# A change to a kernel

A Trainium2 kernel in raw Bass. Each change is traced through the code before it is run; then its result is given, and at the end why.

## The inputs

From the reference program:

~~~python
D_MODEL = 1024
BATCH = 1
SEQ = 256
DEPTH = 2
HEAD_DIM = 64
CONV_CH = D_MODEL // 4
FOX_HEADS = (D_MODEL // 4) // HEAD_DIM
DIL_HEADS = (D_MODEL // 2) // HEAD_DIM
FOX_W = FOX_HEADS * HEAD_DIM
DIL_W = DIL_HEADS * HEAD_DIM
CONV_K = 31
DIL_CONFIGS = ((128, 1), (512, 4), (2048, 16))
BLK = 128
ROPE_THETA = 10000.0
D_FF = 2816
ALPHA = (2 * DEPTH) ** 0.25
BETA = (8 * DEPTH) ** -0.25
LN_EPS = 1e-5
FORGET_BIAS_CENTER = 3.0
IN_WIDTHS = (CONV_CH, CONV_CH, FOX_W, FOX_W, FOX_W, FOX_HEADS, DIL_W, DIL_W, DIL_W)
IN_COLS = sum(IN_WIDTHS)
SPLIT_POINTS = tuple(int(v) for v in np.cumsum(IN_WIDTHS)[:-1])
kernel_name = "hymba_style_conv_fox_dilated_deepnorm"
_drawn_inputs = setup_inputs
def setup_inputs(seed: int = 0) -> dict:
    key = jax.random.key(seed)
    ks = jax.random.split(key, 12)
    f32 = jnp.float32
    x = jax.random.normal(ks[0], (BATCH, SEQ, D_MODEL), f32)
    w_in = jax.random.normal(ks[1], (DEPTH, D_MODEL, IN_COLS), f32) * D_MODEL ** -0.5
    w_o = jax.random.normal(ks[2], (DEPTH, D_MODEL, D_MODEL), f32) * (D_MODEL ** -0.5) * BETA
    forget_bias = FORGET_BIAS_CENTER + 0.5 * jax.random.normal(ks[3], (DEPTH, FOX_HEADS), f32)
    conv_w = jax.random.normal(ks[4], (DEPTH, CONV_K, CONV_CH), f32) * CONV_K ** -0.5
    conv_b = 0.02 * jax.random.normal(ks[5], (DEPTH, CONV_CH), f32)
    conv_ln_g = 1.0 + 0.02 * jax.random.normal(ks[6], (DEPTH, CONV_CH), f32)
    conv_ln_b = 0.02 * jax.random.normal(ks[7], (DEPTH, CONV_CH), f32)
    ffn_w_in = jax.random.normal(ks[8], (DEPTH, 2, D_MODEL, 2 * D_FF), f32) * D_MODEL ** -0.5
    ffn_w_out = jax.random.normal(ks[9], (DEPTH, 2, D_FF, D_MODEL), f32) * (D_FF ** -0.5) * BETA
    ln_g = 1.0 + 0.02 * jax.random.normal(ks[10], (DEPTH, 3, D_MODEL), f32)
    ln_b = 0.02 * jax.random.normal(ks[11], (DEPTH, 3, D_MODEL), f32)
    return {"x": x, "w_in": w_in, "w_o": w_o, "forget_bias": forget_bias,
            "conv_w": conv_w, "conv_b": conv_b, "conv_ln_g": conv_ln_g,
            "conv_ln_b": conv_ln_b, "ffn_w_in": ffn_w_in, "ffn_w_out": ffn_w_out,
            "ln_g": ln_g, "ln_b": ln_b}
def setup_inputs(seed=0):
    import zlib
    import numpy as np
    out = dict(_drawn_inputs(seed))
    spreads = {}
    factors = {'conv_b': 8.0, 'conv_ln_g': 22.221, 'conv_ln_b': 22.446, 'forget_bias': 26.488}
    for name, (base, spread) in spreads.items():
        noise = np.random.default_rng([zlib.crc32(name.encode()), seed]).standard_normal(out[name].shape)
        drawn = base * np.exp(spread * noise) if base else spread * noise
        out[name] = __import__('jax').numpy.asarray(drawn.astype(out[name].dtype))
    for name, factor in factors.items():
        out[name] = (out[name] * factor).astype(out[name].dtype)
    return out
~~~

## The kernel

This version passes the check below. Parts that the changes do not touch are left out, as marked.

~~~python
from contextlib import ExitStack
import numpy as np
import concourse.bass as bass
from concourse import mybir
F32 = mybir.dt.float32
F32R = mybir.dt.float32r
ALU = mybir.AluOpType
ACT = mybir.ActivationFunctionType
AX = mybir.AxisListType
P = 128
SEQ, D, DEPTH = 256, 1024, 2
T = SEQ // P
KT = D // P
BANK = 512
HALVES = D // BANK
HD = 64
CONV_CH, FOX_H, DIL_H, CONV_K = 256, 4, 8, 31
CB = CONV_CH // P
D_FF = 2816
CHUNK = 256
NCH = D_FF // CHUNK
ALPHA = (2 * DEPTH) ** 0.25
SCALE = (0.5, 1.0, 0.5)
EPS = 1e-5
MASKED = -(2.0 ** 100)
# ... lines 26 to 28 left out
FVF = FOX_H * HD + FOX_H
# ... lines 30 to 33 left out
BASE = {0: 0, 1: FFN_UNITS, 2: FFN_UNITS + MIX_UNITS}
UNITS = 2 * FFN_UNITS + MIX_UNITS
RING = 3
UNIT = 4 * BANK
SLOT = KT * FVF
assert UNITS % RING == 0 and all(b % RING == 0 for b in BASE.values()) and SLOT >= UNIT
# ... lines 40 to 42 left out
HEADS = DIL_H + FOX_H
# ... lines 44 to 62 left out
CAUSAL = 3 * P
# ... lines 64 to 71 left out
assert sum(len(r) for r in TAPS_AT.values()) == CONV_K - 1
def consts_array():
# ... lines 74 to 82 stand in the diff
    dil = np.where(count > 0, np.log(np.maximum(count, 1)), MASKED).astype(np.float32)
    fox = np.where(causal, 0.0, MASKED).astype(np.float32)
    def tri(m):
        return np.concatenate([m[0:P, 0:P], m[P:, :]], axis=1)
    le = (np.arange(P)[:, None] <= np.arange(P)[None, :]).astype(np.float32)
    eye = np.eye(P, dtype=np.float32)
    parts = [eye, le, np.ones((P, P), np.float32), -tri(dil), -tri(fox), cos, sgn]
    return np.concatenate([np.ascontiguousarray(p, np.float32) for p in parts], axis=1)
def trunk(nc, x, w_in, w_o, ffn_in, ffn_out, ln_gb, conv_wb, rows, consts, out):
    with ExitStack() as ctx:
        def sb(name, shape, dt=F32):
            return ctx.enter_context(nc.sbuf_tensor(name, shape, dt))
        def sem(name):
            return ctx.enter_context(nc.semaphore(name))
        raw = sb("raw", [P, RING, SLOT])
        w_hi = sb("w_hi", [P, RING, SLOT], F32R)
        w_lo = sb("w_lo", [P, RING, SLOT], F32R)
        xn = sb("xn", [P, T, D])
        xT = sb("xT", [P, KT, 2, SEQ], F32R)
        xT_hi, xT_lo = xT[:, :, 0, :], xT[:, :, 1, :]
        yT_hi = sb("yT_hi", [P, KT, SEQ], F32R)
        yT_lo = sb("yT_lo", [P, KT, SEQ], F32R)
# ... lines 105 to 113 left out
        masked = sb("masked", [P, 2, CAUSAL])
# ... lines 115 to 120 left out
        conv_u = sb("conv_u", [P, T, CONV_CH])
        uT = sb("uT", [P, CB, CONV_K - 1 + SEQ])
# ... lines 123 to 131 stand in the diff
        fqT = sb("fqT", [P, FOX_H // 2, SEQ])
        fkT = sb("fkT", [P, FOX_H // 2, SEQ])
        fv = sb("fv", [P, T, FOX_H * HD])
# ... lines 135 to 138 left out
        sums = sb("sums", [GROWS, SEQ], F32R)
        pick = sb("pick", [GROWS, FOX_H, P], F32R)
        prob = sb("prob", [P, 4, CAUSAL])
        probT = sb("probT", [P, 2, CAUSAL])
        negmax = sb("negmax", [P, 2, T])
        den = sb("den", [P, 2, T])
        rden = sb("rden", [P, 2, T])
# ... lines 146 to 157 stand in the diff
        per = {}
        def counted(name, n):
            s = sem(name)
            per[name] = n
            return s
        raw_loaded = [counted(f"raw_loaded{i}", 32 * UNITS // RING) for i in range(RING)]
# ... lines 164 to 167 left out
        unit_used = counted("unit_used", UNITS)
# ... lines 169 to 189 left out
        gb_loaded = counted("gb_loaded", 3 * 16)
        small_loaded = counted("small_loaded", 32)
# ... lines 192 to 199 stand in the diff
        lf_ready = counted("lf_ready", 2)
        fe_ready = counted("fe_ready", 1)
        fl_ready = counted("fl_ready", 2)
        sums_psum = counted("sums_psum", 1)
        sums_hi_done = counted("sums_hi_done", 1)
        sums_ready = counted("sums_ready", 1)
# ... lines 206 to 213 stand in the diff
        cln_ready = counted("cln_ready", T)
        ya_ready = counted("ya_ready", 1)
# ... lines 216 to 238 left out
        def count(s, l, k):
            return l * per[s.name] + k
        def unit_count(l, u):
            return l * UNITS + u + 1
        def slot_load(l, u_static, c=0):
            return (l * (UNITS // RING) + u_static // RING + c + 1 - (u_static % RING < 2)) * 32
        block = ctx.enter_context(nc.Block())
        @block.sync
        def _(eng):
# ... lines 248 to 257 left out
            def load_ffn_in(l, w, u_static, u, half, c):
                wait_slot(l, u)
                s = u_static % RING
                for g in range(2):
                    dst = raw[:, s, 0:UNIT].rearrange("p (k g n) -> p k g n", k=4, g=2)[:, :, g, :]
                    src = ffn_in_v[bass.ds(2 * l + w, 1), g, :, 4 * half:4 * half + 4, bass.ds(c * CHUNK, CHUNK)]
                    eng.dma_start(dst, src.rearrange("a p k n -> (a p) k n")).then_inc(raw_loaded[s], 16)
            def load_ffn_out(l, w, u_static, u, c):
                wait_slot(l, u)
                s = u_static % RING
                for j in range(2):
                    dst = raw[:, s, 0:UNIT].rearrange("p (k n) -> p k n", k=2)[:, j, :]
                    src = ffn_out_v[bass.ds(2 * l + w, 1), :, bass.ds(2 * c + j, 1), :]
                    eng.dma_start(dst, src.rearrange("a p k n -> (a p) (k n)")).then_inc(raw_loaded[s], 16)
            def load_gb(l, j):
                wait_apart(xn_ready, count(xn_ready, l, 4 * j + 4))
                eng.dma_start(gb[:, :, :].rearrange("p a n -> p (a n)"),
                              ln_gb_v[bass.ds(3 * l + j, 1), :].broadcast_to([P, 2 * D])).then_inc(gb_loaded, 16)
# ... lines 276 to 286 left out
            def load_unit(l, u, view, source):
                wait_slot(l, BASE[1] + u)
                k = source.shape[1] // 2
                for j in range(2):
                    eng.dma_start(view[:, j * k:j * k + k, :], source[:, j * k:j * k + k, :])\
                       .then_inc(raw_loaded[u % RING], 16)
# ... lines 293 to 312 left out
            def load_x(t):
                for h in range(HALVES):
                    cols = slice(h * BANK, (h + 1) * BANK)
                    eng.dma_start(xn[:, t, cols], x[t * P:(t + 1) * P, cols]).then_inc(x_loaded[2 * t + h], 16)
            def load_pieces(u):
                src = ffn_in[0, 0].rearrange("(k p) (g n) -> p k g n", p=P, g=2)
                for k in range(4):
                    dst = raw[:, u, k * BANK:(k + 1) * BANK].rearrange("p (g n) -> p g n", g=2)
                    eng.dma_start(dst, src[:, 4 * u + k, :, 0:CHUNK]).then_inc(piece_loaded[4 * u + k], 16)
# ... lines 322 to 334 left out
        def _(eng):
            def wait_unit(l, u):
                eng.wait_ge(lo_done, unit_count(l, u) + RING)
# ... lines 338 to 340 left out
            def transposes(dst, blocks, last_unit=None):
                for n, blk in enumerate(blocks):
                    m = eng.transpose(dst[:, n * P:(n + 1) * P], blk, ident)
                    if n == 0:
                        frees(m, last_unit)
                return m
            def stage_x(l, j, t, halves=range(HALVES)):
                for h in halves:
# ... lines 349 to 352 left out
                    transposes(bank[2 + h], blocks, unit_used if t == 0 and h == 1 else None).then_inc(xT_psum, 1)
# ... lines 354 to 366 left out
            def project(dst, slot, half, t, width=BANK, kts=4, last_unit=None, parts=("hi", "lo"),
                        ks=None, onto=False):
                wh = w_hi[:, slot, 0:kts * width].rearrange("p (k n) -> p k n", k=kts)
                wl = w_lo[:, slot, 0:kts * width].rearrange("p (k n) -> p k n", k=kts)
                tok = slice(t * P, (t + 1) * P)
                for k in ks or range(kts):
                    kk = kts * half + k
                    if "hi" in parts:
                        m = eng.matmul(dst, xT_hi[:, kk, tok], wh[:, k, :], start=kk == 0 and not onto, stop=False,
                                       skip_group_check=onto)
                        if k == 0:
                            frees(m, last_unit)
                        m = eng.matmul(dst, xT_hi[:, kk, tok], wl[:, k, :], start=False, stop=False,
                                       skip_group_check=onto)
                    if "lo" in parts:
                        m = eng.matmul(dst, xT_lo[:, kk, tok], wh[:, k, :], start=False, stop=kk == KT - 1,
                                       skip_group_check=onto)
                return m
# ... lines 385 to 390 left out
            def out_product(slot, aT, t, ends=None, last_unit=None, halves=range(HALVES), ks=range(2)):
# ... lines 392 to 395 left out
                for h in halves:
                    dst, cols = ybank[2 * t + h][:, :], slice(h * BANK, (h + 1) * BANK)
# ... lines 398 to 413 left out
            def gate_up_T(slot, half, j, last_unit=None):
                wh = w_hi[:, slot, 0:UNIT].rearrange("p (k g n) -> p k g n", k=4, g=2)
                wl = w_lo[:, slot, 0:UNIT].rearrange("p (k g n) -> p k g n", k=4, g=2)
                cols = slice(j * P, (j + 1) * P)
                for g in range(2):
                    dst = bank[2 + j][:, g * SEQ:(g + 1) * SEQ]
# ... lines 420 to 430 left out
            def gate_up_wide(slot, half, j):
                wh = w_hi[:, slot, 0:UNIT].rearrange("p (k g n) -> p k g n", k=4, g=2)
                wl = w_lo[:, slot, 0:UNIT].rearrange("p (k g n) -> p k g n", k=4, g=2)
                cols = slice(j * P, (j + 1) * P)
                for g in range(2):
                    dst = bank[2 * j + g]
# ... lines 437 to 448 left out
            def pieces(u, t):
                tok = slice(t * P, (t + 1) * P)
                for k in range(4):
                    kk, cols = 4 * u + k, slice(k * BANK, (k + 1) * BANK)
# ... lines 453 to 457 left out
                    wait_piece(piece_lo, lo_done, u, k, RING)
# ... lines 459 to 461 left out
            def first_pieces():
# ... lines 463 to 465 left out
                m.then_inc(unit_used, 1)
                for t in range(T):
                    pieces(1, t).then_inc(gu_done, 1)
            def ffn(l, w):
# ... lines 470 to 473 left out
                for t in range(T if l + w > 0 else 0):
# ... lines 475 to 481 left out
                    else:
                        m.then_inc(unit_used, 1)
                    eng.wait_ge(xT_ready, count(xT_ready, l, 8 * w + 2 * t + 2))
                    project(bank[t][:, :], s[1], 1, t).then_inc(gu_done, 1)
                def gate_up(c, last_unit=None):
                    if last_unit is None:
                        eng.wait_ge(h_ready, count(h_ready, l, f * T + c * T))
                    wait_unit(l, b + 3 * c - 1)
                    if last_unit is not None:
                        gate_up_T(s[2], 0, 0, last_unit)
                        gate_up_T(s[2], 0, 1).then_inc(unit_used, 1)
                        hidden_T(l, w)
                    else:
                        gate_up_wide(s[2], 0, 0)
                        gate_up_wide(s[2], 0, 1).then_inc(unit_used, 1)
                    wait_unit(l, b + 3 * c)
                    for j in range(2):
                        m = gate_up_T(s[0], 1, j) if last_unit is not None else gate_up_wide(s[0], 1, j)
# ... lines 500 to 502 left out
                def chunk(c, last_unit=None):
                    gate_up(c, last_unit)
                    if last_unit is not None:
                        eng.wait_ge(sum_begun, count(sum_begun, l, 8 * w + T * HALVES))
                    out_product(s[1], hT[0], 0, last_unit=unit_used)
                    out_product(s[1], hT[0], 1).then_inc(unit_used, 1)
                chunk(1, unit_used)
# ... lines 510 to 512 left out
                out_product(s[1], hT[0], 0, last_unit=unit_used)
                out_product(s[1], hT[0], 1, halves=(0,))
# ... lines 515 to 517 left out
                out_product(s[1], hT[0], 1, halves=(1,)).then_inc(unit_used, 1)
                out_product(s[2], hT[1], 1, ends=y_done, halves=(0,))
                last_products(s[2], hT[1], l + w, 1 - w)
            def scores(l, s):
# ... lines 522 to 524 left out
                    eng.wait_ge(fz_ready, count(fz_ready, l, T))
                elif SLOTS[s - 1][0] == "pair":
                    eng.wait_ge(mx_ready, count(mx_ready, l, 2 * SLOTS[s - 1][1] + 2))
# ... lines 528 to 534 stand in the diff
                        m = eng.matmul(bank[i][:, cols], qs[r, n, t * P:(t + 1) * P], ks[r, n, 0:keys], start=t == 0,
                                       stop=t == 1 and not fox, skip_group_check=True)
                        if s == t == i == 0:
                            frees(m, unit_used)
                        if t == 1 and not fox:
                            m.then_inc(s_done, 1)
                if fox:
                    eng.wait_ge(sums_ready, count(sums_ready, l, 1))
                    eng.wait_ge(pick_ready, 1)
                for i in range(2 if fox else 0):
                    lhs = pick[:, 2 * n + i, :]
                    eng.matmul(bank[i][:, 0:P], lhs, sums[:, 0:P], start=False, stop=False, skip_group_check=True)
                    eng.matmul(bank[i][:, P:CAUSAL], lhs, sums[:, :], start=False, stop=True,
# ... lines 548 to 554 stand in the diff
                           skip_group_check=True).then_inc(sums_psum, 1)
            def conv_out_T(l):
                eng.wait_ge(mx_ready, count(mx_ready, l, HEADS))
# ... lines 558 to 564 left out
                    .then_inc(yaT_psum, 1)
            def probs_T(l, p, i):
                h = 2 * p + i
# ... lines 568 to 573 stand in the diff
                if p > 0:
                    eng.wait_ge(y_ready, count(y_ready, l, p))
                else:
                    eng.wait_ge(sums_ready, count(sums_ready, l, 1))
                if p >= DIL_H // 2:
                    v, n = fv, 2 * p - DIL_H
                else:
                    eng.wait_ge(cv_ready, count(cv_ready, l, T))
                    v, n = cv, 2 * p
                for t, (cols, toks) in enumerate(((slice(0, SEQ), slice(0, SEQ)), (slice(SEQ, CAUSAL), slice(P, SEQ)))):
                    for i in range(2):
# ... lines 585 to 594 stand in the diff
                                   skip_group_check=True)
                    if k == 0:
                        frees(e, last_unit)
                    eng.matmul(dst, wh[:, k, cols], xT_lo[:, kk, :], start=False, stop=False, skip_group_check=True)
                    e = eng.matmul(dst, wl[:, k, cols], xT_hi[:, kk, :], start=False, stop=kk == KT - 1,
                                   skip_group_check=True)
                return e
            def fill(l, u, t, half):
                s, part = u % RING, (u, t, half)
# ... lines 604 to 606 left out
                if u in (9, 10):
                    m = project_T(s, u - 9, 2 * t + half)
                    if u == 10 and half == 1:
                        m.then_inc(proj_done, 1)
                    elif last:
                        m.then_inc(unit_used, 1)
                else:
# ... lines 614 to 618 left out
                    if u == 11 and half == 0:
# ... lines 620 to 622 left out
                    if (u, t, half) == (14, T - 1, 1):
                        last_products(s, yT, l, 2)
                        return
                    m = out_product(s, yT, t, ends=y_done if u == 14 else None, halves=(half,),
# ... lines 627 to 641 stand in the diff
                    if t > 0:
                        stage_x(l, 1, t)
# ... lines 644 to 646 left out
                    if t == T - 1:
                        m.then_inc(unit_used, 1)
                    else:
# ... lines 650 to 679 stand in the diff
                        scores(l, s)
                    groups = FILL[s]
# ... lines 682 to 695 left out
            eng.sem_inc(unit_used, RING - 1)
# ... lines 697 to 703 left out
        def _(eng):
            def split_hi(l, b, u, c=0):
                s = (b + u) % RING
                width = SLOT if b == BASE[1] and u == 6 and isinstance(c, int) else UNIT
                eng.wait_ge(raw_loaded[s], slot_load(l, b + u, c))
                eng.wait_ge(unit_used, unit_count(l, b + u + 3 * c))
                eng.activation(w_hi[:, s, 0:width], raw[:, s, 0:width], ACT.Copy).then_inc(hi_done, 1)
            def pieces_hi(u):
                for k in range(4):
                    cols = slice(k * BANK, (k + 1) * BANK)
                    eng.wait_ge(piece_loaded[4 * u + k], 16)
                    eng.activation(w_hi[:, u, cols], raw[:, u, cols], ACT.Copy)\
                       .then_inc(piece_hi if k < 3 else hi_done, 1)
            def stage_hi(l, j, tiles):
                for t in tiles:
                    for h in range(HALVES):
                        eng.wait_ge(xT_psum, count(xT_psum, l, 4 * j + 2 * t + h + 1))
                        eng.activation(xT_hi[:, 4 * h:4 * h + 4, t * P:(t + 1) * P],
                                       bank[2 + h][:, :].rearrange("p (k n) -> p k n", k=4), ACT.Copy)\
# ... lines 723 to 729 stand in the diff
                    eng.wait_ge(sum_open, 1)
                for h in range(HALVES):
                    eng.wait_ge(xn_ready, count(xn_ready, l, 4 * j + 2 * t + h + 1))
                    eng.activation(ybank[2 * t + h][:, :], xn[:, t, h * BANK:(h + 1) * BANK], ACT.Copy,
                                   scale=ALPHA / SCALE[j]).then_inc(sum_begun, 1)
# ... lines 735 to 737 left out
            def halves_out(l, w, f, c, j):
                eng.wait_ge(gu_done, count(gu_done, l, f * T + j + 1 + c * T))
                eng.wait_ge(h_ready, count(h_ready, l, f * T + c * T))
                eng.activation(gate[:, j, :], bank[2 * j][:, 0:SEQ], ACT.Copy).then_inc(gate_copied, 1)
                eng.wait_ge(hT_ready, count(hT_ready, l, f + c))
                eng.activation(hid[:, j, :], bank[2 * j + 1][:, 0:SEQ], ACT.Copy).then_inc(up_copied, 1)
# ... lines 744 to 746 left out
            def hidden_hi_first(l, w):
                eng.wait_ge(hT_psum, count(hT_psum, l, w + 1))
                eng.activation(hT[0][0], bank[0][:, :].rearrange("p (k n) -> p k n", k=2), ACT.Copy)\
                   .then_inc(hT_hi_done, 1)
            def hidden_hi(l, b, f, c, buf=0):
                eng.wait_ge(h_ready, count(h_ready, l, (f + 1) * T + c * T))
                if buf == 0:
                    eng.wait_ge(unit_used, unit_count(l, b + 3 * c + 1 + RING))
                eng.activation(hT[buf][0], hid[:, :, :], ACT.Copy).then_inc(hT_hi_done, 1)
# ... lines 756 to 795 left out
            def mixer(l):
# ... lines 797 to 800 left out
                for t in range(T):
                    eng.wait_ge(proj_done, count(proj_done, l, t + 1))
                    eng.activation(egate[:, t, :], bank[t][:, CONV_CH:2 * CONV_CH], ACT.Sigmoid)\
                       .then_inc(egate_ready, 1)
                    split_hi(l, b, 3 + t)
# ... lines 806 to 822 stand in the diff
                    eng.activation(fv[:, t, :], bank[t][:, 0:FOX_H * HD], ACT.Copy).then_inc(fv_ready, 1)
                split_hi(l, b, 9)
                eng.wait_ge(fe_ready, count(fe_ready, l, 1))
# ... lines 826 to 833 stand in the diff
                    eng.activation(cv[:, t, :], ybank[2 + t][:, :], ACT.Copy).then_inc(cv_ready, 1)
                def probs_out(p, i):
                    eng.wait_ge(pT_psum, count(pT_psum, l, 2 * p + i + 1))
                    eng.activation(probT[:, i, :], bank[2][:, 0:CAUSAL], ACT.Copy).then_inc(pT_ready, 1)
                def exponent(p, i):
                    h = 2 * p + i
                    eng.wait_ge(mx_ready, count(mx_ready, l, h + 1))
                    for t, cols in enumerate((slice(0, P), slice(P, CAUSAL))):
                        e = eng.activation(prob[:, h % 4, cols], masked[:, i, cols], ACT.Exp, scale=-1.0,
                                           bias=negmax[:, i, t:t + 1], accum_out=den[:, i, t:t + 1])
                    e.then_inc(exp_done, 1)
                for s in range(STEPS):
# ... lines 846 to 852 left out
                    if s == 0:
                        eng.wait_ge(sums_psum, count(sums_psum, l, 1))
                        eng.activation(sums[:, :], bank[3][0:GROWS, 0:SEQ], ACT.Copy).then_inc(sums_hi_done, 1)
                    if lagged:
                        probs_out(SLOTS[s - 1][1], 1)
# ... lines 858 to 864 stand in the diff
                        split_hi(l, b, HI_AT[s])
                    if lagged:
                        pair = SLOTS[s - 1][1]
                        eng.wait_ge(pv_done, count(pv_done, l, pair + 1))
                        eng.activation(yT_hi[:, Y_KT[pair], :], bank[3][:, 0:SEQ], ACT.Copy).then_inc(y_hi_done, 1)
# ... lines 870 to 875 left out
                    if s == CONV_SLOT + 1:
                        eng.wait_ge(yaT_psum, count(yaT_psum, l, 1))
                        eng.activation(yT_hi[:, 0:CB, :], bank[2][:, :].rearrange("p (k n) -> p k n", k=CB), ACT.Copy)\
# ... lines 879 to 888 left out
        def _(eng):
            def split_lo(l, b, u, c=0):
                s = (b + u) % RING
                width = SLOT if b == BASE[1] and u == 6 and isinstance(c, int) else UNIT
                eng.wait_ge(hi_done, count(hi_done, l, b + u + 1 + 3 * c))
                eng.tensor_tensor(w_lo[:, s, 0:width], raw[:, s, 0:width], w_hi[:, s, 0:width].bitcast(F32),
                                  ALU.subtract).then_inc(lo_done, 1)
            def pieces_lo(u):
                for k in range(4):
                    cols = slice(k * BANK, (k + 1) * BANK)
# ... lines 899 to 902 left out
                    eng.tensor_tensor(w_lo[:, u, cols], raw[:, u, cols], w_hi[:, u, cols].bitcast(F32), ALU.subtract)\
                       .then_inc(piece_lo if k < 3 else lo_done, 1)
            def stage_lo(l, j, t):
                for h in range(HALVES):
                    eng.wait_ge(xT_hi_done, count(xT_hi_done, l, 4 * j + 2 * t + h + 1))
                    part = (slice(None), slice(4 * h, 4 * h + 4), slice(t * P, (t + 1) * P))
# ... lines 909 to 918 left out
            def layer_norm(l, j, next_unit):
                def step(t, k):
                    return count(ln_step, l, 5 * (T * j + t) + k)
                for t in range(T):
                    for h in range(HALVES):
                        eng.wait_ge(y_done, count(y_done, l, HALVES * (T * j + t) + h + 1))
                        eng.bn_stats(stats[:, t, h, :], ybank[2 * t + h][:, :]).then_inc(ln_step, 1)
# ... lines 926 to 932 left out
                    for h in range(HALVES):
                        cols = slice(h * BANK, (h + 1) * BANK)
                        eng.scalar_tensor_tensor(xn[:, t, cols], ybank[2 * t + h][:, :], mv[:, t, 0:1], gb[:, 0, cols],
                                                 ALU.subtract, ALU.mult).then_inc(ln_step, 1)
                    eng.wait_ge(rstd_ready, count(rstd_ready, l, RSTD_AT[j] + t + 1))
                    for h in range(HALVES):
                        cols = slice(h * BANK, (h + 1) * BANK)
                        eng.wait_ge(ln_step, step(t, 4 + h))
                        eng.scalar_tensor_tensor(xn[:, t, cols], xn[:, t, cols], rstd[:, t:t + 1], gb[:, 1, cols],
                                                 ALU.mult, ALU.add).then_inc(xn_ready, 1)
                    if next_unit is not None:
# ... lines 944 to 946 left out
                        if t == T - 1:
                            eng.wait_ge(lo_done, unit_count(l, next_unit) + RING)
# ... lines 949 to 952 left out
            def gated_wide(l, w, f, c, j):
# ... lines 954 to 958 left out
                eng.tensor_tensor(hid[:, j, :], bank[2 * j + 1][:, SEQ:2 * SEQ], hid[:, j, :], ALU.add)\
# ... lines 960 to 962 left out
                eng.tensor_tensor(hid[:, j, :], gate[:, j, :], hid[:, j, :], ALU.mult).then_inc(h_ready, 1)
# ... lines 964 to 1000 left out
                layer_norm(l, 2 * w, None if last else (UNITS if w else BASE[1]) + 1)
            def gated_conv_input(l, t):
# ... lines 1003 to 1025 stand in the diff
                        src, w = uT[:, cb, k:k + SEQ], cwb[:, cb, k:k + 1]
                        if k == 0:
                            eng.tensor_scalar(acc[:, cb, :], src, w, cwb[:, cb, CONV_K:CONV_K + 1], ALU.mult, ALU.add)\
                               .then_inc(conv_step, 1)
                        else:
                            eng.wait_ge(conv_step, count(conv_step, l, CB * (k - 1) + cb + 1))
                            eng.scalar_tensor_tensor(acc[:, cb, :], src, w, acc[:, cb, :], ALU.mult, ALU.add)\
                               .then_inc(conv_step, 1)
            def conv_norm_first(l):
                src = bank[0]
                eng.wait_ge(convT_psum, count(convT_psum, l, 1))
                for t in range(T):
                    eng.bn_stats(stats[:, t, 0, :], src[:, t * CONV_CH:(t + 1) * CONV_CH]).then_inc(cln_step, 1)
# ... lines 1039 to 1041 left out
                for t in range(T):
                    eng.wait_ge(cln_step, count(cln_step, l, T + t + 1))
                    eng.tensor_scalar(vareps[:, t:t + 1], mv[:, t, 1:2], EPS, None, ALU.add).then_inc(var_ready, 1)
                    eng.scalar_tensor_tensor(ya[:, t, :], src[:, t * CONV_CH:(t + 1) * CONV_CH], mv[:, t, 0:1], conv_g,
                                             ALU.subtract, ALU.mult).then_inc(cln_step, 1)
            def conv_norm_second(l):
                for t in range(T):
                    eng.wait_ge(rstd_ready, count(rstd_ready, l, RSTD_CONV + t + 1))
                    eng.wait_ge(cln_step, count(cln_step, l, 2 * T + t + 1))
                    eng.scalar_tensor_tensor(ya[:, t, :], ya[:, t, :], rstd[:, t:t + 1], conv_b, ALU.mult, ALU.add)\
                       .then_inc(cln_ready, 1)
            def gate_sums(l):
                for t in range(T):
                    eng.wait_ge(fv_ready, count(fv_ready, l, t + 1))
                    eng.tensor_tensor(fz[:, t, :], bank[t][:, FOX_H * HD:FVF], fbias, ALU.add).then_inc(fz_ready, 1)
                eng.wait_ge(fz_ready, count(fz_ready, l, T))
                eng.scalar_tensor_tensor(fe[:, :, :], fz[:, :, :], -1.0, fz[:, :, :], ALU.mult, ALU.min)\
# ... lines 1059 to 1064 left out
            def gate_sums_lo(l):
                eng.wait_ge(sums_hi_done, count(sums_hi_done, l, 1))
                low = slice(LOW, GROWS)
                eng.tensor_tensor(sums[low, :], bank[3][low, 0:SEQ], sums[low, :].bitcast(F32), ALU.subtract)\
                   .then_inc(sums_ready, 1)
            def mask_and_max(l, h):
                eng.wait_ge(s_done, count(s_done, l, h + 1))
                for t, cols in enumerate((slice(0, P), slice(P, CAUSAL))):
                    at = slice(CAUSAL * (h >= DIL_H) + cols.start, CAUSAL * (h >= DIL_H) + cols.stop)
                    e = eng.tensor_tensor_reduce(masked[:, h % 2, cols], bank[h % 2][:, cols], masks[:, at], 1.0,
                                                 3.0e38, ALU.add, ALU.min, negmax[:, h % 2, t:t + 1])
# ... lines 1076 to 1079 left out
            def normalise(l, h):
                eng.wait_ge(rden_done, count(rden_done, l, h + 1))
                for t, cols in enumerate((slice(0, P), slice(P, CAUSAL))):
                    e = eng.tensor_scalar(prob[:, h % 4, cols], prob[:, h % 4, cols], rden[:, h % 2, t:t + 1], None,
                                          ALU.mult)
                e.then_inc(p_ready, 1)
            def y_split_lo(l, s):
                if s >= 2 and SLOTS[s - 2][0] == "pair":
                    pair = SLOTS[s - 2][1]
                    eng.wait_ge(y_hi_done, count(y_hi_done, l, pair + 1))
                    eng.tensor_tensor(yT_lo[:, Y_KT[pair], :], bank[3][:, 0:SEQ], yT_hi[:, Y_KT[pair], :].bitcast(F32),
                                      ALU.subtract).then_inc(y_ready, 1)
            def mixer(l):
# ... lines 1093 to 1098 left out
                eng.wait_ge(small_loaded, count(small_loaded, l, 32))
                eng.wait_ge(uT_ready, count(uT_ready, l, 1))
# ... lines 1101 to 1115 stand in the diff
                taps(l, TAPS_AT["unit", 9])
                split_lo(l, b, 10)
# ... lines 1118 to 1149 left out
            eng.sem_inc(lo_done, RING)
# ... lines 1151 to 1154 left out
            unit_row = [ident[0:GROWS, row:row + FOX_H].rearrange("p (h o) -> p h o", o=1).broadcast_to([GROWS, FOX_H, P])
                        for row in (0, LOW)]
            eng.tensor_tensor(pick[:, :, :], unit_row[0], unit_row[1], ALU.add).then_inc(pick_ready, 1)
# ... lines 1158 to 1214 left out
~~~

## The check

Each version is built for the chip and then run in the instruction-level simulator with its race detector on. The run must end, and the outputs must be finite and agree with the reference within bounds. A version can fail by a data race, a semaphore race, a deadlock, NaN or inf, wrong values, a read of memory that it has not written, or a refusal by the build. The simulator fills memory that was never written with NaN and refuses most reads of bytes that still belong to an earlier tile.

## Change 1, to the kernel above

~~~diff
--- before.py
+++ after.py
@@ -74,9 +74,9 @@
     pos = np.arange(SEQ, dtype=np.float32)
     inv = (1.0 / (np.float32(10000.0) ** (np.arange(0, HD, 2, dtype=np.float32) / np.float32(HD)))).astype(np.float32)
     ang = (pos[:, None] * inv[None, :]).astype(np.float32)
-    cos = np.cos(ang).astype(np.float32).reshape(T, P, 32).transpose(1, 0, 2).reshape(P, -1)
-    sin = np.sin(ang).astype(np.float32)
-    sgn = np.concatenate([-sin, sin], axis=1).reshape(T, P, 64).transpose(1, 0, 2).reshape(P, -1)
+    cos = np.tile(np.cos(ang).astype(np.float32).T, (4, 1))
+    sin = np.sin(ang).astype(np.float32).T
+    sgn = np.concatenate([-sin, sin, -sin, sin], axis=0)
     q, k = np.arange(SEQ)[:, None], np.arange(SEQ)[None, :]
     causal = k <= q
     count = (causal & (q - k <= 128)).astype(int) + (causal & ((q - k) % 4 == 0)) + (causal & ((q - k) % 16 == 0))
@@ -123,9 +123,8 @@
         acc = sb("acc", [P, CB, SEQ])
         ya = sb("ya", [P, T, CONV_CH])
         yb = sb("yb", [P, T, CONV_CH])
-        rope_c = sb("rope_c", [P, DIL_H * HD])
-        rope_s = sb("rope_s", [P, DIL_H * HD])
-        qk = sb("qk", [P, 2, DIL_H * HD])
+        qk_raw = sb("qk_raw", [P, 2, DIL_H // 2, SEQ])
+        qk_swap = sb("qk_swap", [P, 2, DIL_H // 2, SEQ])
         qT = sb("qT", [P, DIL_H // 2, SEQ])
         kT = sb("kT", [P, DIL_H // 2, SEQ])
         cv = sb("cv", [P, T, DIL_H * HD])
@@ -146,12 +145,12 @@
         bank = [ctx.enter_context(nc.psum_tensor(f"bank{i}", [P, BANK], F32)) for i in range(4)]
         ybank = [ctx.enter_context(nc.psum_tensor(f"ybank{i}", [P, BANK], F32)) for i in range(4)]
         at, view = 0, []
-        for width in (P, 2 * P, 2 * CAUSAL, T * 32, T * 64):
+        for width in (P, 2 * P, 2 * CAUSAL, SEQ, SEQ):
             view.append(cst[:, at:at + width])
             at += width
         ident, le_ones, masks, cos_t, sin_t = view
-        cos_t = cos_t.rearrange("p (t e) -> p t e", t=T)
-        sin_t = sin_t.rearrange("p (t e) -> p t e", t=T)
+        cos_t = cos_t.rearrange("p (o n) -> p o n", o=1)
+        sin_t = sin_t.rearrange("p (o n) -> p o n", o=1)
         conv_g = small[:, 0:CONV_CH]
         conv_b = small[:, CONV_CH:2 * CONV_CH]
         fbias = small[:, 2 * CONV_CH:2 * CONV_CH + FOX_H]
@@ -192,8 +191,10 @@
         proj_done = counted("proj_done", 6 * T)
         egate_ready = counted("egate_ready", T)
         u_ready = counted("u_ready", T)
-        rope_mul = counted("rope_mul", 2 * T)
-        rope_ready = counted("rope_ready", 2 * T)
+        qk_copied = counted("qk_copied", 4)
+        swap_loaded = [counted(f"swap_loaded{n}", 4 * 16) for n in range(2)]
+        rope_mul = counted("rope_mul", 4)
+        rope_ready = counted("rope_ready", 2)
         cv_ready = counted("cv_ready", T)
         fv_ready = counted("fv_ready", T)
         fz_ready = counted("fz_ready", T)
@@ -206,8 +207,7 @@
         pick_ready = sem("pick_ready")
         uT_psum = counted("uT_psum", 1)
         uT_ready = counted("uT_ready", 1)
-        qk_psum = counted("qk_psum", 2 * T)
-        qkT_ready = counted("qkT_ready", 2 * T + 2)
+        fqkT_ready = counted("fqkT_ready", 2)
         conv_step = counted("conv_step", CB * CONV_K)
         convT_psum = counted("convT_psum", 1)
         cln_step = counted("cln_step", 3 * T)
@@ -528,7 +528,10 @@
                 fox = p >= DIL_H // 2
                 n = p - fox * DIL_H // 2
                 qs, ks = (fqT, fkT) if fox else (qT, kT)
-                eng.wait_ge(qkT_ready, count(qkT_ready, l, 2 * T + 2 * fox))
+                if fox:
+                    eng.wait_ge(fqkT_ready, count(fqkT_ready, l, 2))
+                else:
+                    eng.wait_ge(rope_ready, count(rope_ready, l, 2))
                 for t, (cols, keys) in enumerate(((slice(0, P), P), (slice(P, CAUSAL), SEQ))):
                     for i in range(2):
                         r = slice(i * HD, (i + 1) * HD)
@@ -548,7 +551,6 @@
                                skip_group_check=True).then_inc(s_done, 1)
             def gate_sums_T(l):
                 eng.wait_ge(lf_ready, count(lf_ready, l, 2))
-                eng.wait_ge(qkT_ready, count(qkT_ready, l, 2 * T))
                 dst = bank[3][0:GROWS, :]
                 eng.matmul(dst[:, 0:SEQ], lf[:, 0, :], le_ones, start=True, stop=False, skip_group_check=True)
                 eng.matmul(dst[:, P:SEQ], lf[:, 1, :], le_ones[:, 0:P], start=False, stop=True,
@@ -568,6 +570,8 @@
                 eng.wait_ge(p_ready, count(p_ready, l, h + 1))
                 if h > 0:
                     eng.wait_ge(pT_ready, count(pT_ready, l, h))
+                else:
+                    eng.wait_ge(uT_ready, count(uT_ready, l, 1))
                 transposes(bank[2], [prob[:, h % 4, j * P:(j + 1) * P] for j in range(3)]).then_inc(pT_psum, 1)
             def values(l, p):
                 eng.wait_ge(pT_ready, count(pT_ready, l, 2 * p + 2))
@@ -585,10 +589,11 @@
                         m = eng.matmul(bank[3][i * HD:(i + 1) * HD, toks], v[:, t, (n + i) * HD:(n + i + 1) * HD],
                                        probT[:, i, cols], start=t == 0, stop=t == 1)
                 m.then_inc(pv_done, 1)
-            def project_T(slot, half, m, last_unit=None):
+            def project_T(slot, half, m, last_unit=None, first_bank=0):
                 wh = w_hi[:, slot, 0:UNIT].rearrange("p (k n) -> p k n", k=4)
                 wl = w_lo[:, slot, 0:UNIT].rearrange("p (k n) -> p k n", k=4)
-                dst, cols = ybank[m // 2][:, (m % 2) * SEQ:(m % 2 + 1) * SEQ], slice(m * P, (m + 1) * P)
+                dst = ybank[first_bank + m // 2][:, (m % 2) * SEQ:(m % 2 + 1) * SEQ]
+                cols = slice(m * P, (m + 1) * P)
                 for k in range(4):
                     kk = 4 * half + k
                     e = eng.matmul(dst, wh[:, k, cols], xT_hi[:, kk, :], start=kk == 0 and m % 2 == 0, stop=False,
@@ -627,15 +632,6 @@
                                     last_unit=unit_used if u == 11 and first else None)
                     if u < 14 and last:
                         m.then_inc(unit_used, 1)
-            def rotated_T(l, which, last_unit):
-                for n in which:
-                    eng.wait_ge(rope_ready, count(rope_ready, l, n + 1))
-                    if n == 1:
-                        eng.wait_ge(uT_ready, count(uT_ready, l, 1))
-                    if n >= 2:
-                        eng.wait_ge(qkT_ready, count(qkT_ready, l, n - 1))
-                    transposes(bank[3 - n % T], [qk[:, n % T, p * P:(p + 1) * P] for p in range(4)],
-                               last_unit if n % T == 0 else None).then_inc(qk_psum, 1)
             def mixer(l):
                 b = BASE[1]
                 for t in range(T):
@@ -650,30 +646,39 @@
                         wait_unit(l, b + 1)
                     eng.wait_ge(xT_ready, count(xT_ready, l, 4 + 2 * t + 2))
                     project(bank[t][:, :], 1, 1, t).then_inc(proj_done, 1)
-                def halves(u, dst, last_unit=None, between=None, at=None):
+                def halves(u, dst):
                     for half in range(2):
                         wait_unit(l, b + u + half)
                         for t in range(T):
                             m = project(dst[t][:, :], (u + half) % RING, half, t,
-                                        last_unit=last_unit if half == t == 0 else None)
+                                        last_unit=unit_used if half == t == 0 else None)
                             if half == 1:
                                 m.then_inc(proj_done, 1)
                             if half == 0 and t == T - 1:
                                 m.then_inc(unit_used, 1)
-                            if half == 0 and t == at:
+                def halves_T(u, first_bank, between=None):
+                    for half in range(2):
+                        wait_unit(l, b + u + half)
+                        for m in range(4):
+                            e = project_T((u + half) % RING, half, m, unit_used if half == m == 0 else None, first_bank)
+                            if half == 1 and m % 2 == 1:
+                                e.then_inc(proj_done, 1)
+                            if half == 0 and m == 3:
+                                e.then_inc(unit_used, 1)
+                            if half == 0 and m == 1 and between is not None:
                                 between()
                 def conv_input_T():
                     eng.wait_ge(u_ready, count(u_ready, l, T))
                     transposes(bank[2], [conv_u[:, t, cb * P:(cb + 1) * P] for cb in range(CB) for t in range(T)])\
                         .then_inc(uT_psum, 1)
-                halves(2, ybank[0:2], unit_used, conv_input_T, 0)
-                halves(4, ybank[2:4], unit_used)
-                rotated_T(l, range(2), unit_used)
+                halves_T(2, 0, conv_input_T)
+                halves_T(4, 2)
                 wait_unit(l, b + 6)
                 for t in range(T):
-                    project(bank[t][:, 0:FVF], 6 % RING, 0, t, FVF, KT).then_inc(proj_done, 1)
-                eng.wait_ge(rope_mul, count(rope_mul, l, 2 * T))
-                halves(7, ybank[2:4], unit_used, lambda: rotated_T(l, range(2, 4), None), 1)
+                    project(bank[t][:, 0:FVF], 6 % RING, 0, t, FVF, KT,
+                            last_unit=unit_used if t == 0 else None).then_inc(proj_done, 1)
+                eng.wait_ge(qk_copied, count(qk_copied, l, 4))
+                halves(7, ybank[2:4])
                 eng.wait_ge(setup_done, 1)
                 for s in range(STEPS):
                     if s < CONV_SLOT:
@@ -723,7 +728,7 @@
                            .then_inc(xT_hi_done, 1)
             def begin_sum(l, j, t):
                 if j == 1 and t == 0:
-                    eng.wait_ge(qkT_ready, count(qkT_ready, l, 2 * T + 2))
+                    eng.wait_ge(fqkT_ready, count(fqkT_ready, l, 2))
                 elif j == 1:
                     eng.wait_ge(cv_ready, count(cv_ready, l, T))
                 elif l == j == 0:
@@ -806,17 +811,22 @@
                 eng.wait_ge(uT_psum, count(uT_psum, l, 1))
                 eng.activation(uT[:, :, CONV_K - 1:], bank[2][:, :].rearrange("p (c n) -> p c n", c=CB), ACT.Copy)\
                    .then_inc(uT_ready, 1)
+                def rotary_out(n):
+                    for i in range(2):
+                        eng.wait_ge(proj_done, count(proj_done, l, T * (n + 1) + i + 1))
+                        eng.activation(qk_raw[:, n, 2 * i:2 * i + 2, :],
+                                       ybank[2 * n + i][:, :].rearrange("p (k n) -> p k n", k=2), ACT.Copy,
+                                       scale=(-HD ** -0.5, 1.0)[n]).then_inc(qk_copied, 1)
+                    eng.wait_ge(qk_copied, count(qk_copied, l, 2 * n + 2))
+                    for g in range(4):
+                        to, of = 32 * g, 32 * (g + 1 - 2 * (g % 2))
+                        eng.dma_start(qk_swap[to:to + 32, n, :, :], qk_raw[of:of + 32, n, :, :])\
+                           .then_inc(swap_loaded[n], 16)
                 split_hi(l, b, 5)
+                rotary_out(0)
                 split_hi(l, b, 6)
                 split_hi(l, b, 7)
-                def rotated_out(n):
-                    t = n % T
-                    eng.wait_ge(qk_psum, count(qk_psum, l, n + 1))
-                    dst = (qT, kT)[n // T]
-                    eng.activation(dst[:, :, t * P:(t + 1) * P], bank[3 - t][:, :].rearrange("p (k n) -> p k n", k=4),
-                                   ACT.Copy, scale=-HD ** -0.5 if n < T else 1.0).then_inc(qkT_ready, 1)
-                rotated_out(0)
-                rotated_out(1)
+                rotary_out(1)
                 split_hi(l, b, 8)
                 for t in range(T):
                     eng.wait_ge(proj_done, count(proj_done, l, 3 * T + t + 1))
@@ -826,8 +836,6 @@
                 eng.activation(fl[:, :, :], fe[:, :, :], ACT.Exp).then_inc(fl_ready, 1)
                 eng.wait_ge(fl_ready, count(fl_ready, l, 1))
                 eng.activation(fl[:, :, :], fl[:, :, :], ACT.Ln, bias=1.0).then_inc(fl_ready, 1)
-                rotated_out(2)
-                rotated_out(3)
                 split_hi(l, b, 10)
                 for t in range(T):
                     eng.wait_ge(proj_done, count(proj_done, l, 4 * T + t + 1))
@@ -858,7 +866,7 @@
                     for i in range(2 if s == FQ_STEP else 0):
                         eng.wait_ge(proj_done, count(proj_done, l, 5 * T + i + 1))
                         eng.activation((fqT, fkT)[i][:, :, :], ybank[i][:, :].rearrange("p (k n) -> p k n", k=2),
-                                       ACT.Copy, scale=(-HD ** -0.5, 1.0)[i]).then_inc(qkT_ready, 1)
+                                       ACT.Copy, scale=(-HD ** -0.5, 1.0)[i]).then_inc(fqkT_ready, 1)
                     if s in BEGIN_AT and s != FQ_STEP:
                         begin_sum(l, 1, BEGIN_AT[s])
                     if s in HI_AT and s < CONV_SLOT:
@@ -1003,23 +1011,17 @@
                 eng.wait_ge(egate_ready, count(egate_ready, l, t + 1))
                 eng.tensor_tensor(conv_u[:, t, :], bank[t][:, 0:CONV_CH], egate[:, t, :], ALU.mult)\
                    .then_inc(u_ready, 1)
-            def rope(l, n):
-                t, src = n % T, ybank[n]
-                eng.wait_ge(proj_done, count(proj_done, l, T + n + 1))
-                if n > 0:
-                    eng.wait_ge(rope_ready, count(rope_ready, l, n))
-                eng.tensor_tensor(rope_c[:, :].rearrange("p (g e) -> p g e", e=32),
-                                  src[:, :].rearrange("p (g e) -> p g e", e=32),
-                                  cos_t[:, t:t + 1, :].broadcast_to([P, 2 * DIL_H, 32]), ALU.mult)
-                halves = dict(h=DIL_H, s=2)
-                swapped = src[:, :].rearrange("p (h s e) -> p h s e", **halves)[:, :, ::-1, :]
-                sin4 = sin_t[:, t, :].rearrange("p (h s e) -> p h s e", h=1, s=2).broadcast_to([P, DIL_H, 2, 32])
-                eng.tensor_tensor(rope_s[:, :].rearrange("p (h s e) -> p h s e", **halves), swapped, sin4, ALU.mult)\
-                   .then_inc(rope_mul, 1)
-                if n >= T:
-                    eng.wait_ge(qk_psum, count(qk_psum, l, n - T + 1))
-                eng.wait_ge(rope_mul, count(rope_mul, l, n + 1))
-                eng.tensor_tensor(qk[:, n % T, :], rope_c[:, :], rope_s[:, :], ALU.add).then_inc(rope_ready, 1)
+            def rope_cos(l, n):
+                eng.wait_ge(qk_copied, count(qk_copied, l, 2 * n + 2))
+                eng.tensor_tensor((qT, kT)[n][:, :, :], qk_raw[:, n, :, :],
+                                  cos_t.broadcast_to([P, DIL_H // 2, SEQ]), ALU.mult).then_inc(rope_mul, 1)
+            def rope_sin(l, n):
+                eng.wait_ge(swap_loaded[n], count(swap_loaded[n], l, 64))
+                eng.tensor_tensor(qk_swap[:, n, :, :], qk_swap[:, n, :, :],
+                                  sin_t.broadcast_to([P, DIL_H // 2, SEQ]), ALU.mult).then_inc(rope_mul, 1)
+                eng.wait_ge(rope_mul, count(rope_mul, l, 2 * n + 2))
+                eng.tensor_tensor((qT, kT)[n][:, :, :], (qT, kT)[n][:, :, :], qk_swap[:, n, :, :], ALU.add)\
+                   .then_inc(rope_ready, 1)
             def taps(l, which):
                 for k in which:
                     for cb in range(CB):
@@ -1101,15 +1103,15 @@
                 taps(l, range(1))
                 taps(l, TAPS_AT["unit", 4])
                 split_lo(l, b, 5)
-                rope(l, 0)
+                rope_cos(l, 0)
                 split_lo(l, b, 6)
-                rope(l, 1)
                 taps(l, TAPS_AT["unit", 6])
                 split_lo(l, b, 7)
-                rope(l, 2)
-                rope(l, 3)
+                rope_sin(l, 0)
+                rope_cos(l, 1)
                 split_lo(l, b, 8)
                 gate_sums(l)
+                rope_sin(l, 1)
                 taps(l, TAPS_AT["unit", 8])
                 split_lo(l, b, 9)
                 log_gates(l)
~~~

### Trace

1. Hunks in order.
- Consts: `cos` becomes [128, 256] and `sgn` [128, 256].
- SBUF: `rope_c`, `rope_s`, `qk` go; `qk_raw`, `qk_swap` [P, 2, 4, 256] come.
- Views: widths `SEQ, SEQ`, rearranged to [P, 1, 256].
- Semaphores: `qk_psum`, `qkT_ready` go; `qk_copied` (4), `swap_loaded[0..1]` (64 each), `fqkT_ready` (2) come; `rope_mul` stays 4, `rope_ready` becomes 2.
- PE: `scores` waits change; `gate_sums_T` loses a wait; `probs_T` gains `uT_ready`; `project_T` gains `first_bank`; `rotated_T` goes; `halves_T` comes for units 2 to 5; unit 6 takes `last_unit`.
- ACT: `begin_sum` wait renamed; `rotary_out` replaces `rotated_out` and issues DMAs; fox copies increment `fqkT_ready`.
- DVE: `rope` splits into `rope_cos` and `rope_sin`, placed anew.

2. Constants. `ang` is [256, 32]; its transpose tiled four times is [128, 256]. `sgn` stacks -sin, sin, -sin, sin over 32 rows each. The order eye 128, le plus ones 256, masks 768, then 256 and 256 matches the view widths. `cst`'s declaration and load are left out; whether its width follows `consts` is not visible.

3. Rotation values. `project_T` puts weight columns m*128.. on partitions, so pair m has its heads at 0 and 64, each in halves of 32. For g = 0, 1, 2, 3, `of` = 32, 0, 96, 64. Row e < 32 gets x1·cos + x2·(-sin); row e ≥ 32 gets x2·cos + x1·sin. That is rotary. The q scale -1/8 is applied once, at the `qk_raw` copy. `scores` reads `qs[r, n, ...]` with n the pair and r 64 rows, which matches.

4. PSUM accumulation. Is the second half bank safe without `start`? Half 0, m = 0, k = 0 starts and clears ybank[first_bank]; m = 1 has `start` False on clear columns and overwrites; m = 2 starts the next bank. Half 1 begins at kk = 4 and never starts. The Trainium skill's PSUM page says a starting matmul clears the whole bank and later matmuls overwrite where the bit is clear. m = 1 comes wholly after m = 0's start, and no other start hits that bank in between. Closed.

5. `unit_used` tally. Old: unit 1 freed at first matmul of unit 2, unit 2 at its end, 3 at the first of 4, 4 at its end, 5 by `rotated_T` n = 0, 6 at the first of 7, 7 at its end. New: `half == m == 0` in `halves_T(2, 0, ...)` frees 1, `m == 3` frees 2; `halves_T(4, 2)` frees 3 and 4; unit 6's `last_unit=unit_used if t == 0` frees 5; `halves(7)` frees 6 and 7. One each, same order. The freeing instruction is k = 0's first matmul, never the one that carries `proj_done`.

6. `proj_done`. Unit 1 gives 2; `halves_T(2)` half 1 at m = 1 and 3 gives 3, 4; `halves_T(4)` 5, 6; unit 6 7, 8; `halves(7)` 9, 10; unit 10 11, 12. `rotary_out(0)` waits 3, 4; n = 1 waits 5, 6; fv waits 7, 8; cv 9, 10; fox 11, 12. Count 3 means m = 0 and 1 are complete in ybank[0], while PE goes on in ybank[1]: no bank shared.

7. PSUM reuse after the removed waits.
- ybank[2:4]: `halves(7)` overwrites after `qk_copied` 4, and ACT is then the only reader. Closed.
- ybank[0:2]: next written by unit 9 later in PE order. Closed by the same wait.
- bank[2]: `conv_input_T` writes it, ACT reads it and raises `uT_ready`. The old second write was `rotated_T` n = 1. Of the visible writers the next is `probs_T` h = 0, which gains the `uT_ready` wait.
- bank[3]: `gate_sums_T` had waited for `rotated_out`'s copies. Those are gone; earlier contents were stage transposes, whose readers end before `xT_ready`, waited for unit 1.
- bank[0:2] at unit 6: `conv_input_T` still waits `u_ready` T, so conv reads are done. `scores` still has `fz_ready` for the unit 6 readers.

8. Deadlock walk. ACT: `split_hi` 3, 4, uT copy, 5, `rotary_out(0)`, 6, 7, `rotary_out(1)`, 8. `split_hi` 5 needs unit 2 freed (half 0, m = 3). `rotary_out(0)` needs unit 3 projected: hi and lo of 3 come earlier. `split_hi` 6 needs unit 3 freed, at the first matmul of unit 4, whose split is earlier. `split_hi` 7 needs unit 4 freed. `rotary_out(1)` needs unit 5's lo.
DVE: `split_lo` 5, then `rope_cos(0)` on `qk_copied` 2, available from ACT without unit 5 or 6 projected. `split_lo` 6, 7, `rope_sin(0)` on the DMAs, `rope_cos(1)` on `qk_copied` 4, which needs no projection past unit 5. `split_hi` 8 needs unit 5 freed by unit 6's first matmul, and lo 6 is already done. `gate_sums` needs fv, after unit 6. `rope_sin(1)` has its DMAs issued before `split_hi` 8. PE at `halves(7)` waits on `qk_copied` 4 and lo 7. No cycle.

9. DMA and semaphores. Before the swap, ACT waits `qk_copied` 2n + 2, so completed writes are read rather than issued ones. Four DMAs of 16 on `swap_loaded[n]` make 64, and `rope_sin` waits `count(..., 64)`, the full total. The Trainium skill's DMA page says partial totals prove nothing with several in flight, but the full total does. ACT-issued DMA is ordinary hardware generation; 32 partitions, dim 0 only, contiguous rows. Destinations 0, 32, 64, 96 are disjoint and cover all 128 partitions, so `rope_sin` reads no unwritten byte.

10. DVE dependences. `rope_mul` runs cos(0) 1, sin(0) 2, cos(1) 3, sin(1) 4; waits are 2 and 4, before the adds on qT and kT. In-place operands have identical addresses. All SBUF inputs start at partition 0, so no quadrant mismatch. `rope_ready` 2 precedes PE reads of both qT and kT.

11. Layer 1 reuse. Does the second-layer DMA overwrite `qk_swap` while DVE of layer 0 reads it? ACT waited `mx_ready` in layer 0, which follows `s_done`, which follows `rope_ready` 2. That orders `qk_raw`, `qk_swap`, and DVE's `s_done` waits order qT, kT. Closed.

12. Space. Removed 2048 + 2048 + 4096 = 8192 bytes; added 8192 + 8192, plus 1280 of constants: growth 9472. Printed allocations, but for the few bytes of `negmax`, `den` and `rden`: weights 3 × 24960 = 74880; xn 8192; xT and yT 32768; masked 3072; conv_u, acc, ya, yb 8192; uT 2288; new pair 16384; qT, kT, cv 12288; fq, fk, fv 6144; sums, pick, prob, probT 12288; subtotal 176496. Left-out ones inferred from use: cst 6656, gb 8192, small 2064, egate 2048, gate and hid 4096, and about 1.3 KiB of small pieces: about 200,900 against about 208 KiB. The declarations are left out, so this stays an estimate; it fits by about 12,000 bytes.

13. Weighing. No race, miscount, cycle or wrong value was found. The riskiest new access is the partition-swapping DMA of `qk_raw` into `qk_swap`, closed by the `qk_copied` wait before it and the 64 count after. The residual risk is SBUF space and the unseen `cst` width. The forecast is that it passes.

Verdict before the run: it passes the check (chance of passing: 85 in 100).

### Result

The version passed the check. It also gave the right result on a Trainium2 chip.

## Why change 1 passed

A near version failed with a semaphore race:

~~~text
SemaphoreRace: Activation (I-4025) increments semaphore 135:swap_loaded from 64 to 80 and is not ordered after DVE (I-4982)'s wait for it >= 64, which can be met by Activation (I-4010) (incremented it to 16), Activation (I-4011) (incremented it to 32), Activation (I-4012) (incremented it to 48), Activation (I-4013) (incremented it to 64) and also by Activation (I-4011) (incremented it to 32), Activation (I-4012) (incremented it to 48), Activation (I-4013) (incremented it to 64) and this update: on hardware the wait may pass after either.
~~~

From that version to this one:

~~~diff
--- before.py
+++ after.py
@@ -193,5 +193,5 @@
         u_ready = counted("u_ready", T)
         qk_copied = counted("qk_copied", 4)
-        swap_loaded = counted("swap_loaded", 2 * 4 * 16)
+        swap_loaded = [counted(f"swap_loaded{n}", 4 * 16) for n in range(2)]
         rope_mul = counted("rope_mul", 4)
         rope_ready = counted("rope_ready", 2)
@@ -822,5 +822,5 @@
                         to, of = 32 * g, 32 * (g + 1 - 2 * (g % 2))
                         eng.dma_start(qk_swap[to:to + 32, n, :, :], qk_raw[of:of + 32, n, :, :])\
-                           .then_inc(swap_loaded, 16)
+                           .then_inc(swap_loaded[n], 16)
                 split_hi(l, b, 5)
                 rotary_out(0)
@@ -1017,5 +1017,5 @@
                                   cos_t.broadcast_to([P, DIL_H // 2, SEQ]), ALU.mult).then_inc(rope_mul, 1)
             def rope_sin(l, n):
-                eng.wait_ge(swap_loaded, count(swap_loaded, l, 64 * (n + 1)))
+                eng.wait_ge(swap_loaded[n], count(swap_loaded[n], l, 64))
                 eng.tensor_tensor(qk_swap[:, n, :, :], qk_swap[:, n, :, :],
                                   sin_t.broadcast_to([P, DIL_H // 2, SEQ]), ALU.mult).then_inc(rope_mul, 1)
~~~

The swap is the easiest place to break. `rotary_out(0)` and `rotary_out(1)` each issue four DMAs, and ACT never waits for DVE's `rope_sin(0)` before issuing the second four.

In the near version all eight DMAs raised one `swap_loaded`, and `rope_sin(0)` waited for 64. The message shows the fault: that wait can be met by I-4010 to I-4013, or by I-4011 to I-4013 plus I-4025, which raises the count from 64 to 80. So 64 did not prove that the first group had landed. I-4025 is likely the first DMA of the n = 1 group.

The passing lines give each group its own semaphore: `counted(f"swap_loaded{n}", 4 * 16) for n in range(2)`, `.then_inc(swap_loaded[n], 16)` and `wait_ge(swap_loaded[n], count(swap_loaded[n], l, 64))`. Within a layer only four DMAs of 16 reach each semaphore, so 64 needs all four.

The next layer's increments come after that wait through `rope_ready`, which `scores` waits for, then `s_done`, and then ACT's wait on `mx_ready`.

The rule that a wait must not be reachable by different increments comes from the message. The Trainium skill's DMA page gives the same hazard for two DMAs in flight that share one semaphore.

The trace in hindsight. The forecast was right. Step 9 decided it: four DMAs of 16 on `swap_loaded[n]` against a wait for 64. It did not ask whether the n = 1 DMAs could meet the n = 0 wait, the risk that the split semaphore removes. Step 11's chain also covers the semaphores across layers, though it was argued for the buffers. Step 5's last sentence fits only the frees passed as `last_unit`: units 2, 4 and 7 are freed by the last matmul of half 0, which carries no `proj_done` either. The space count recomputes: growth 9472, printed part as listed 176496, estimate about 200,900 of about 208 KiB. Steps 2 and 12 rested on left-out declarations, as both said; the pass settles that `cst` and the space suffice. Step 7's account of bank[3] leaned on left-out `xT_ready` lines.

To carry over. When a change issues several groups of DMAs whose consumers wait per group, check whether a later group's increments can meet an earlier group's wait. Unless the later group is ordered after that wait or after the increments that the wait counts, or the wait is for the full total of all the groups, each group needs its own semaphore.
